# A change to a kernel

A Trainium2 kernel in raw Bass. Each change is traced through the code before it is run; then its result is given, and at the end why.

## The inputs

From the reference program:

~~~python
D_MODEL = 1024
BATCH = 1
SEQ = 1024
DEPTH = 1
DEC_BATCH = 8
DEC_SEQ = 16
PAST_LEN = 256
CHUNK = 64
QBLOCK = 128
HEAD_DIM = 64
N_HEADS = D_MODEL // HEAD_DIM
GROUP_HEADS = N_HEADS // 4
SB_HEADS = GROUP_HEADS
SWA_HEADS = GROUP_HEADS
SWA_KV_HEADS = max(1, SWA_HEADS // 2)
SWA_GROUP = SWA_HEADS // SWA_KV_HEADS
WINDOW = 128
DIFF_HEADS = GROUP_HEADS
DIFF_QK_DIM = HEAD_DIM // 2
FOX_HEADS = GROUP_HEADS
D_FF = 4 * D_MODEL
PLE_DIM = 256
NUM_BUCKETS = 32
MAX_DISTANCE = 128
T5_HEADS = SWA_HEADS + DIFF_HEADS
RMS_EPS = 1e-6
NEG_INF = -1e30
IN_WIDTHS = ((SB_HEADS * HEAD_DIM,) * 3
             + (SWA_HEADS * HEAD_DIM, SWA_KV_HEADS * HEAD_DIM, SWA_KV_HEADS * HEAD_DIM)
             + (DIFF_HEADS * HEAD_DIM,) * 3
             + (FOX_HEADS * HEAD_DIM,) * 3
             + (FOX_HEADS,))
D_IN = sum(IN_WIDTHS)
kernel_name = "hybrid_streaming_encoder_step"
_drawn_inputs = setup_inputs
def setup_inputs(seed: int = 0) -> dict:
    key = jax.random.key(seed)
    ks = jax.random.split(key, 26)
    nrm = lambda k, shape, sc: jax.random.normal(k, shape, jnp.float32) * sc
    wk = min(WINDOW, PAST_LEN)
    return {
        "x_prompt": nrm(ks[0], (BATCH, SEQ, D_MODEL), 1.0),
        "x_sample": nrm(ks[1], (DEC_BATCH, DEC_SEQ, D_MODEL), 1.0),
        "cache_a_kv": nrm(ks[2], (DEPTH, DEC_BATCH, PAST_LEN, 2, SB_HEADS, HEAD_DIM), 1.0),
        "cache_b_kv": nrm(ks[3], (DEPTH, DEC_BATCH, wk, 2, SWA_KV_HEADS, HEAD_DIM), 1.0),
        "cache_c_kv": nrm(ks[4], (DEPTH, DEC_BATCH, PAST_LEN, 2, DIFF_HEADS, HEAD_DIM), 1.0),
        "cache_d_kv": nrm(ks[5], (DEPTH, DEC_BATCH, PAST_LEN, 2, FOX_HEADS, HEAD_DIM), 1.0),
        "cache_d_logf": jax.nn.log_sigmoid(2.0 + nrm(ks[6], (DEPTH, DEC_BATCH, PAST_LEN, FOX_HEADS), 0.5)),
        "p_prompt": nrm(ks[7], (DEPTH, BATCH, SEQ, PLE_DIM), 1.0),
        "p_sample": nrm(ks[8], (DEPTH, DEC_BATCH, DEC_SEQ, PLE_DIM), 1.0),
        "g_attn": 1.0 + nrm(ks[9], (DEPTH, D_MODEL), 0.05),
        "w_in": nrm(ks[10], (DEPTH, D_MODEL, D_IN), D_MODEL ** -0.5),
        "b_f": 2.0 + nrm(ks[11], (DEPTH, FOX_HEADS), 0.1),
        "swa_sinks": nrm(ks[12], (DEPTH, SWA_HEADS), 0.5),
        "lam_q": nrm(ks[13], (DEPTH, 2, DIFF_QK_DIM), 0.1),
        "lam_k": nrm(ks[14], (DEPTH, 2, DIFF_QK_DIM), 0.1),
        "diff_gain": 1.0 + nrm(ks[15], (DEPTH, HEAD_DIM), 0.05),
        "rel_bias": nrm(ks[16], (NUM_BUCKETS, T5_HEADS), 0.1),
        "w_out": nrm(ks[17], (DEPTH, D_MODEL, D_MODEL), D_MODEL ** -0.5),
        "g_mlp": 1.0 + nrm(ks[18], (DEPTH, D_MODEL), 0.05),
        "w_up": nrm(ks[19], (DEPTH, D_MODEL, D_FF), D_MODEL ** -0.5),
        "w_down": nrm(ks[20], (DEPTH, D_FF, D_MODEL), D_FF ** -0.5),
        "w_ple_gate": nrm(ks[21], (DEPTH, D_MODEL, D_MODEL), D_MODEL ** -0.5),
        "w_ple_proj": nrm(ks[22], (DEPTH, PLE_DIM, D_MODEL), PLE_DIM ** -0.5),
        "g_final": 1.0 + nrm(ks[23], (D_MODEL,), 0.05),
    }
def setup_inputs(seed=0):
    import zlib
    import numpy as np
    out = dict(_drawn_inputs(seed))
    spreads = {}
    factors = {'cache_d_logf': 6.569, 'swa_sinks': 8.0, 'lam_q': 3.683, 'lam_k': 6.49, 'diff_gain': 3.221}
    for name, (base, spread) in spreads.items():
        noise = np.random.default_rng([zlib.crc32(name.encode()), seed]).standard_normal(out[name].shape)
        drawn = base * np.exp(spread * noise) if base else spread * noise
        out[name] = __import__('jax').numpy.asarray(drawn.astype(out[name].dtype))
    for name, factor in factors.items():
        out[name] = (out[name] * factor).astype(out[name].dtype)
    return out
~~~

## The kernel

This version passes the check below. Parts that the changes do not touch are left out, as marked.

~~~python
from contextlib import ExitStack
import concourse.bass as bass
from concourse import mybir
F32 = mybir.dt.float32
F32R = mybir.dt.float32r
ALU = mybir.AluOpType
ACT = mybir.ActivationFunctionType
AX = mybir.AxisListType
P = 128
D = 1024
SEQ = 1024
DEC_B, DEC_S, PAST = 8, 16, 256
TILES = (SEQ + DEC_B * DEC_S) // P
SAMPLE = TILES - 1
KD = D // P
HD = 64
# ... lines 17 to 29 left out
BAND = 384
# ... lines 31 to 39 left out
def encoder(nc, i, o):
    with ExitStack() as ctx:
        def sem(name):
            return ctx.enter_context(nc.semaphore(name))
# ... lines 44 to 46 left out
        k2 = {g: [nc.dram_tensor(f"k_turned_{g}_{n}", ((1 if g == "B" else 2) * P, TILES * P), F32).ap() for n in PARTS] for g in GROUPS}
        kc2 = {g: [nc.dram_tensor(f"k_cache_turned_{g}_{n}", ((1 if g == "B" else 2) * P, DEC_B * (P if g == "B" else PAST)), F32).ap()
                   for n in PARTS] for g in GROUPS}
        heads = nc.dram_tensor("head_rows", (TILES * P, D), F32).ap()
        toep = nc.dram_tensor("bias_rows", (8, P * BAND), F32).ap()
# ... lines 52 to 63 left out
        def w_load(sp, s, r, src, first=False):
            if not first:
                sp.wait_ge(w_lo, s - RAW + 1)
            sp.dma_start(wraw[:, r, 0:src.shape[-1]], src).then_inc(w_in[r], 16)
# ... lines 68 to 102 left out
        with ExitStack() as mem:
            def sb(name, shape, dt=F32):
                return mem.enter_context(nc.sbuf_tensor(name, shape, dt))
# ... lines 106 to 189 left out
            with nc.Block() as block:
                @block.sync
                def _(sp):
# ... lines 193 to 204 left out
                    def cache_load(x):
# ... lines 206 to 209 left out
                        src = i[f"cache_{g.lower()}_kv"][512 * y:512 * y + 512, 0:w].rearrange("(s p) c -> p s c", p=P)
                        sp.dma_start(craw[:, x % 2, :, 0:w], src).then_inc(c_in[x % 2], 16)
# ... lines 212 to 228 left out
                    for row, src in ((lq, "lam_q"), (lk, "lam_k"), (dg, "diff_gain")):
                        sp.dma_start(row[:, :], i[src].partition_broadcast(P)).then_inc(z_in, 16)
# ... lines 231 to 249 left out
                    sp.dma_start(o["d_logf_prompt"].rearrange("(t p) h -> p t h", p=P), gl[:, 0:SAMPLE, :]).then_inc(z_out, 16)
                    sp.dma_start(o["d_logf_sample"], gl[:, SAMPLE, :]).then_inc(z_out, 16)
# ... lines 252 to 260 left out
                def _(pool):
# ... lines 262 to 265 left out
                    def k_rows_out(x):
                        _, u = TURN_LIST[x]
                        f = u[1]
                        if u[0] == "k" and x + 1 == k_turned(f):
# ... lines 270 to 272 left out
                            if g == "B":
                                nc.gpsimd.dma_start(o["b_kv_prompt"][:, 0:P], krow[:, SAMPLE - 1, :]).then_inc(st_k, 16)
                                nc.gpsimd.dma_start(o["b_kv_sample"].rearrange("(b n) c -> b n c", b=DEC_B)[:, P - DEC_S:P, 0:P],
                                                    krow[:, SAMPLE, :]).then_inc(st_k, 16)
                            else:
                                nc.gpsimd.dma_start(o[f"{g.lower()}_kv_prompt"].rearrange("(t p) c -> p t c", p=P)[:, :, own],
                                                    krow[:, 0:SAMPLE, :]).then_inc(st_k, 16)
                                nc.gpsimd.dma_start(o[f"{g.lower()}_kv_sample"][:, own], krow[:, SAMPLE, :]).then_inc(st_k, 16)
# ... lines 281 to 293 left out
                def _(act):
                    def square(t):
# ... lines 296 to 298 left out
                        nc.scalar.activation(xn[:, t % 2, :], xr[:, t % 2, :], ACT.Square, accum_out=ss[:, t:t + 1]).then_inc(sq, 1)
                        act.wait_ge(ms_d, t + 1)
                        nc.scalar.activation(rm[:, t:t + 1], ms[:, t:t + 1], ACT.Sqrt).then_inc(rm_d, 1)
                    def gates():
# ... lines 303 to 305 left out
                        nc.scalar.activation(ga[:, :, :], ga[:, :, :], ACT.Exp, scale=-1.0).then_inc(z_a, 1)
                        act.wait_ge(z_a, 2)
                        nc.scalar.activation(ga[:, :, :], ga[:, :, :], ACT.Ln, bias=1.0).then_inc(z_a, 1)
# ... lines 309 to 352 left out
                    def qk_out(m):
# ... lines 354 to 356 left out
                        for part, src in enumerate((stage_hi(m), stage_lo(m))):
                            act.dma_start(dst[part][P * pair:P * pair + P, GT * n:GT * n + GT], src.bitcast(F32)).then_inc(st_q[m % 2], 16)
# ... lines 359 to 385 left out
                    for t in range(TILES):
                        if t == 4:
                            gates()
                        if t == 8:
                            act.wait_ge(l_v, 2)
                            nc.scalar.activation(lam[:, 2:4], lam[:, 0:2], ACT.Exp).then_inc(l_a, 1)
                        values_hi(TILES + t, FIRST_V2 + t, 512)
                @block.vector
                def _(dve):
                    def scale(t):
                        dve.wait_ge(sq, t + 1)
                        nc.vector.tensor_scalar(ms[:, t:t + 1], ss[:, t:t + 1], 1.0 / D, EPS, ALU.mult, ALU.add).then_inc(ms_d, 1)
# ... lines 398 to 459 left out
                    nc.vector.tensor_tensor(new[:, :, :], msk[:, C_BK4:C_END].rearrange("p (b h) -> p b h", b=DEC_B),
                                            gl[:, SAMPLE, :].unsqueeze(1).broadcast_to((P, DEC_B, 4)), ALU.mult).then_inc(z_v, 1)
# ... lines 462 to 466 left out
                    for n, (src, dst) in enumerate(((fp, fps), (fs[:, :], fss[:, :]))):
                        dve.wait_ge(z_v, 6)
                        nc.vector.tensor_tensor_scan(dst, src, src, 0.0, ALU.add, ALU.min).then_inc(z_v, 1)
# ... lines 470 to 484 left out
                def _(pe):
                    def gate_rows():
                        pe.wait_ge(z_in, 112)
                        pe.wait_ge(z_v, 3)
                        for t in range(SAMPLE):
# ... lines 490 to 495 left out
                    def gate_columns():
                        pe.wait_ge(z_v, 8)
                        for t in range(SAMPLE):
                            nc.tensor.transpose(pc[:, 4 * t:4 * t + 4], fps[:, t * P:(t + 1) * P], ident[0:4, 0:4])
                        pe.wait_ge(z_v, 9)
                        nc.tensor.matmul(pc[:, 4 * SAMPLE:4 * TILES], fsb[:, :], msk[0:32, C_QH:C_QH + 4], start=True, stop=True).then_inc(z_pe, 1)
# ... lines 502 to 539 left out
                    def turn_bank(x):
# ... lines 541 to 551 left out
                        for y, src in enumerate(srcs):
                            last = nc.tensor.transpose(TP[x % 2][:, y * P:(y + 1) * P], src, ident)
# ... lines 554 to 595 left out
        with ExitStack() as mem:
            def sb(name, shape, dt=F32):
                return mem.enter_context(nc.sbuf_tensor(name, shape, dt))
            W = 1024
            vr, vc = sb("v_rows", [P, 2, TILES, P]), sb("v_cache_rows", [P, 2, 16, P])
            qt = [sb(f"q_turned_{n}", [P, 2, TILES * P], F32R) for n in ("straight", "crossed")]
            kt = sb("k_turned", [P, 2, TILES * P], F32R)
# ... lines 603 to 607 left out
            ident_r = sb("ident_rounded", [P, P], F32R)
# ... lines 609 to 612 left out
            pr = [sb(f"probs{x}", [P, W]) for x in range(4)]
# ... lines 614 to 619 left out
            st_ = sb("stats", [P, 64])
            S = [mem.enter_context(nc.psum_tensor(f"scores{x}", [P, W], F32)) for x in range(2)]
            TB = [mem.enter_context(nc.psum_tensor(f"turns{x}", [P, 512], F32)) for x in range(3)]
            OP = mem.enter_context(nc.psum_tensor("outs", [P, 512], F32))
# ... lines 624 to 626 left out
            NAMES = {
                "job_in0": "loads of the even head", "job_in1": "loads of the odd head",
                "small_in0": "biases, gates and scalars of the even head", "small_in1": "of the odd head",
                "ks_in0": "cached keys of the even head", "ks_in1": "cached keys of the odd head",
                "turned": "PE: a bank of transposes is full", "v_in0": "loads of the values of a pair of heads of A or C",
                "v_in1": "the same of B or D", "spread": "GpSimd: the sample's queries and new keys are spread",
                "read0": "bank 0 is evacuated", "read1": "bank 1", "read2": "bank 2",
                "s_full": "PE: a unit's scores are in PSUM",
                "a_abs": "A: |z|", "a_exp": "A: exp(-|z|)", "a_ln": "A: ln(1 + exp(-|z|))",
                "a_sp": "A: softplus(z)", "a_sum": "A: summed from the newest key back",
                "a_logw": "A: log weights, the scores have been read", "a_ready": "A: weights can be transposed",
                "b_max": "B: negated row maximum without the sink", "m_ready": "B, C, D: a unit's negated row maximum",
                "e_ready": "B, C, D: a unit's exponentials, its scores have been read",
                "b_sink": "B: the sink's exponential",
                "c_recip": "C: 1 / the second map's row sum", "c_lam": "C: the second map's factor",
                "f_gates": "D: the sample's gates, queries less keys", "f_ready": "D: with their mask", "f_scores": "D: scores with gates",
                "c_ready": "C: weights can be transposed",
                "bd_ready": "GpSimd: the sample's weights for new keys, spread", "ot_full": "PE: the sample's output, turned",
                "ot_read": "it is in SBUF", "o_full": "PE: a tile's output is in PSUM", "o_read": "it is in SBUF",
                "o_sum": "B: row sum with the sink", "o_recip": "B, C, D: 1 / row sum",
                "n_sq": "C: squared outputs", "n_sum": "C: their sums", "n_mean": "C: mean squares", "n_ln": "C: their logs",
                "n_rstd": "C: 1 / rms", "n_scaled": "C: outputs scaled by it", "n_done": "C: the head's output is normed",
                "bias_near": "B: the negated sink; C: the sample's bias", "bias_sum": "B, C: a head's near bias with its mask",
                "bias_hi": "B, C: its high part", "bias_ready": "B, C: a head's bias tiles",
                "stored0": "an even head's output is stored", "stored1": "an odd head's",
            }
            q = {name: sem("att_" + name) for name in NAMES}
            JOBS = [(g, h) for pair in ("AB", "CD") for h in range(4) for g in pair]
            NT = TILES * len(JOBS)
            def group(i):
                return JOBS[i // TILES][0]
            def odd(i):
                return i // TILES % 2
            def value_buf(i):
                return GROUPS.index(group(i)) % 2
            def is_sample(i):
                return i % TILES == SAMPLE
            def cached(g):
                return 1 if g == "B" else 2
            def gated(i):
                return group(i) == "D" and not is_sample(i)
            def keys(i):
                n = P * (i % TILES + 1)
                if is_sample(i):
                    return P * cached(group(i)) + DEC_S
                return min(n, 2 * P) if group(i) == "B" else n
            def blocks(i):
                return cached(group(i)) + 1 if is_sample(i) else keys(i) // P
            def first_block(i):
                return i % TILES - keys(i) // P + 1
            UNITS = [(i, m) for i in range(NT) for m in range(2 if group(i) == "C" else 1)]
# ... lines 678 to 689 stand in the diff
                return sum(group(x) in groups for x, _ in UNITS[:u])
            ORDER = []
            for i_ in range(NT):
                ORDER += [("tile", i_, b) for b in range(0, blocks(i_), 4)]
            WHERE = {c: n for n, c in enumerate(ORDER)}
            def loads(g):
                return 12 if g == "C" else 6
            def small_loads(g):
                return {"A": 0, "B": 10, "C": 10, "D": 2 + DEC_B}[g]
            def nth(job):
                return sum(g == JOBS[job][0] for g, _ in JOBS[:job])
            def pairs_loaded(job):
# ... lines 702 to 706 left out
            def cache_loads(g):
                return 4 if g == "C" else 2
            def after(eng, name, k):
                if k > 0:
                    eng.wait_ge(q[name], k)
            def wait_read(eng, n):
                after(eng, f"read{n % 3}", n // 3 + 1)
            def wait_tile_turned(eng, i):
                last = WHERE[("tile", i, 4 * ((blocks(i) - 1) // 4))] + 1 if i >= 0 else 0
                after(eng, "turned", last)
            def wait_weights(eng, i):
                g = group(i)
                if g in "AC":
                    name = "a_ready" if g == "A" else "c_ready"
                    after(eng, name, tiles_before(i, g) + 1)
                else:
                    after(eng, "e_ready", units_before(UNIT[(i, 0)], "BCD") + 1)
            def unit_at(name, i, m):
                return units_before(UNIT[(i, m)], "BCD") + 1
            def weight_buffers(i):
                x = 2 * (i % 2)
                return (x, x + 1) if group(i) in "AC" else (x + i // 2 % 2,)
            def wait_weights_free(eng, i):
                wait_tile_turned(eng, max((k for k in range(i) if set(weight_buffers(k)) & set(weight_buffers(i))), default=-1))
            def probs(i):
                return pr[weight_buffers(i)[0]]
# ... lines 733 to 738 left out
            def banks(i, scalar):
                every = list(range(0, blocks(i), 4))
                by_scalar = every if group(i) != "A" else every[:-1]
                return by_scalar if scalar else [b for b in every if b not in by_scalar]
            def evacuate_tile(eng, copy, i):
                for b in banks(i, eng is nc.scalar):
                    n = WHERE[("tile", i, b)]
# ... lines 746 to 748 left out
                    copy(pt[i % 2][:, b * P:b * P + k], TB[n % 3][:, 0:k]).then_inc(q[f"read{n % 3}"], 1)
            with nc.Block() as block:
                @block.sync
                def _(sp):
                    def body():
                        for job, (g, h) in enumerate(JOBS):
                            j, e = h // 2, h % 2
                            x = job % 2
                            kvh = j if g == "B" else h
# ... lines 758 to 760 left out
                            if g in "BC":
                                hb = h + (4 if g == "C" else 0)
                                src = toep[bass.ds(hb, 1), 127:127 + P * (BAND - 1)].rearrange("o (p c) -> (o p) c", p=P)
                                sp.dma_start(bi[:, x, :], src[:, 0:2 * P]).then_inc(small, 16)
                                src = toep[bass.ds(hb, 1), 127:127 + DEC_S * (BAND - 1)].rearrange("o (p c) -> (o p) c", p=DEC_S)
                                for b in range(DEC_B):
                                    sp.dma_start(bs[b * DEC_S:(b + 1) * DEC_S, x, 0:P + DEC_S], src[:, 0:P + DEC_S]).then_inc(small, 16)
                                src = i["rel_bias"][15, bass.ds(hb, 1)] if g == "C" else i["swa_sinks"][bass.ds(h, 1)]
                                sp.dma_start(hs[:, x:x + 1], src.partition_broadcast(P)).then_inc(small, 16)
                            if g == "D":
# ... lines 771 to 775 left out
                            for m in range(HD // half):
                                of_q, at_hi, at_lo = bass.ds(HD * h + half * m, half), 2 * half * m, 2 * half * m + half
                                of_k = bass.ds(HD * kvh + half * m, half)
                                if job == 0:
                                    for cols, loaded in ((slice(0, 512), first_in), (slice(512, TILES * P), done)):
                                        for part, to in ((0, at_hi), (1, at_lo)):
                                            sp.dma_start(kt[to:to + half, x, cols].bitcast(F32), k2[g][part][of_k, cols]).then_inc(loaded, 16)
# ... lines 783 to 786 left out
                                for part, to in ((0, at_hi), (1, at_lo)):
                                    sp.dma_start(kt[to:to + half, x, :].bitcast(F32), k2[g][part][of_k, :]).then_inc(done, 16)
# ... lines 789 to 791 left out
                            if e == 0:
                                v, nb = GROUPS.index(g) % 2, DEC_B * cached(g)
                                w = HD if g == "B" else P
                                cache = i[f"cache_{g.lower()}_kv"]
                                vcol = 128 if g == "B" else 256
# ... lines 797 to 808 left out
                def _(pool):
                    pool.wait_ge(a_set, 4)
                    pool.sem_inc(pool_passed, 1)
                    def spread_new(job):
                        s = job * TILES + SAMPLE
                        n = keys(s)
# ... lines 815 to 819 left out
                    def spread_operands(job):
# ... lines 821 to 830 left out
                        nc.gpsimd.tensor_copy(ks[:, e, :, n:n + DEC_S], by_sequence(kt[:, e, SEQ:SEQ + P])).then_inc(q["spread"], 1)
                    def norm(job):
# ... lines 833 to 837 left out
                        nc.gpsimd.tensor_tensor(x, x, st_[:, 52:52 + TILES].unsqueeze(2).broadcast_to((P, TILES, HD)), ALU.mult).then_inc(q["n_scaled"], 1)
                        after(pool, "n_scaled", e + 1)
                        nc.gpsimd.tensor_tensor(x, x, dg[:, :].unsqueeze(1).broadcast_to((P, TILES, HD)), ALU.mult).then_inc(q["n_done"], 1)
                    def body():
                        spread_operands(0)
                        for job in range(len(JOBS)):
# ... lines 844 to 846 left out
                            if JOBS[job][0] == "C":
# ... lines 848 to 850 left out
                def _(act):
                    nc.scalar.preload_act_table_set("natural_log_exp_and_others")
                    def softplus(i):
                        k = tiles_before(i, "A") + 1
                        b, z = pr[weight_buffers(i)[1]][:, 0:keys(i)], score(i, 0)[:, 0:keys(i)]
                        after(act, "s_full", UNIT[(i, 0)] + 1)
                        if i >= 2 and group(i - 2) != "A":
# ... lines 858 to 860 left out
                        nc.scalar.activation(b, b, ACT.Exp, scale=-1.0).then_inc(q["a_exp"], 1)
                        after(act, "a_exp", k)
                        nc.scalar.activation(b, b, ACT.Ln, bias=1.0).then_inc(q["a_ln"], 1)
                    def stick_weights(i):
                        after(act, "a_logw", tiles_before(i, "A") + 1)
                        wait_weights_free(act, i)
                        nc.scalar.activation(probs(i)[:, 0:keys(i)], cs[i % 2][:, 0:keys(i)], ACT.Exp).then_inc(q["a_ready"], 1)
                    def exponentials(i):
                        g, x, n = group(i), i % 2, keys(i)
                        for m in range(2 if g == "C" else 1):
                            mx, sm = (24 + 2 * x + m, 28 + 2 * (i % 4) + m) if g == "C" else (x, 8 + i % 4)
                            src = probs(i) if gated(i) else score(i, m)
# ... lines 873 to 883 stand in the diff
                        after(act, "n_ln", e + 1)
                        nc.scalar.activation(st_[:, 52:52 + TILES], st_[:, 52:52 + TILES], ACT.Exp, scale=-0.5).then_inc(q["n_rstd"], 1)
                    def store(job):
                        (g, h), x = JOBS[job], job % 2
                        if g == "C":
                            after(act, "n_done", nth(job) + 1)
                        else:
                            after(act, "o_read", TILES * (job + 1))
                        act.dma_start(heads[:, 256 * GROUPS.index(g) + HD * h:256 * GROUPS.index(g) + HD * h + HD].rearrange("(t p) d -> p t d", p=P),
                                      ob[:, x, :, :]).then_inc(q[f"stored{x}"], 16)
                    def body():
                        softplus(0)
                        for s in range(NT + 4):
                            if 1 <= s <= NT and group(s - 1) == "A":
                                stick_weights(s - 1)
                            g = group(s) if s < NT else None
                            if 2 <= s < NT + 2:
# ... lines 901 to 904 left out
                            if g == "C":
                                exponentials(s)
                            if g in ("B", "D"):
                                exponentials(s)
                            if s + 1 < NT and group(s + 1) == "A":
                                softplus(s + 1)
                            if s >= 7 and is_sample(s - 7) and group(s - 7) == "C":
                                norm(nth((s - 7) // TILES))
                            late = 9 if s >= 9 and group(s - 9) == "C" and is_sample(s - 9) else 4
                            if s >= late and is_sample(s - late) and (group(s - late) == "C") == (late == 9):
# ... lines 915 to 921 left out
                def _(dve):
                    nc.vector.tensor_copy(ident_r[:, :], ident).then_inc(a_set, 1)
# ... lines 924 to 927 left out
                    def sample_gates(job):
                        e = job % 2
                        small_loaded(dve, job)
                        nc.vector.tensor_scalar(bs[:, e, :], bs[:, e, :], fq[:, e, SAMPLE:TILES], -1.0, ALU.subtract, ALU.mult).then_inc(q["f_gates"], 1)
# ... lines 932 to 934 left out
                    def bias(job):
# ... lines 936 to 938 left out
                        m = C_BM if g == "B" else C_CM
                        if g == "B":
# ... lines 941 to 951 left out
                    def stick_breaking(i):
                        n, x, k = keys(i), i % 2, tiles_before(i, "A")
                        b, c, z = pr[weight_buffers(i)[1]][:, 0:n], cs[x][:, 0:n], score(i, 0)[:, 0:n]
# ... lines 955 to 959 left out
                        after(dve, "a_sum", k + 1)
                        nc.vector.tensor_tensor(c, z, c, ALU.subtract).then_inc(q["a_logw"], 1)
                    def maximum(i):
                        g, x, n = group(i), i % 2, keys(i)
                        for m in range(2 if g == "C" else 1):
                            u = UNIT[(i, m)]
                            col = 24 + 2 * x + m if g == "C" else x
                            after(dve, "s_full", u + 1)
                            src = score(i, m)
                            if gated(i):
                                wait_weights_free(dve, i)
                                src = probs(i)
# ... lines 972 to 983 stand in the diff
                        dve.wait_ge(q["e_ready"], unit_at("e_ready", i, 1))
                        nc.vector.reciprocal(st_[:, 16 + x:17 + x], st_[:, sum1:sum1 + 1]).then_inc(q["c_recip"], 1)
                    def map_factor(i):
                        x, sum0 = i % 2, 28 + 2 * (i % 4)
                        after(dve, "c_recip", tiles_before(i, "C") + 1)
                        nc.vector.scalar_tensor_tensor(st_[:, 18 + x:19 + x], st_[:, sum0:sum0 + 1], lam[:, 1:2], st_[:, 16 + x:17 + x],
                                                       ALU.mult, ALU.mult).then_inc(q["c_lam"], 1)
                    def combine(i):
                        x, n = i % 2, keys(i)
                        p0, p1 = pr[2 * x][:, 0:n], pr[2 * x + 1][:, 0:n]
# ... lines 994 to 1000 stand in the diff
                            col = 44 + i % 4
                            after(dve, "o_sum", tiles_before(i, "B") + 1)
                        else:
                            col = 28 + 2 * (i % 4) if group(i) == "C" else 8 + i % 4
                            dve.wait_ge(q["e_ready"], unit_at("e_ready", i, 0))
                        nc.vector.reciprocal(st_[:, 48 + i % 4:49 + i % 4], st_[:, col:col + 1]).then_inc(q["o_recip"], 1)
                    def out(i):
                        g, e, t, x = group(i), odd(i), i % TILES, i % 2
                        dst, src = ob[:, e, t, :], OP[:, HD * x:HD * (x + 1)]
                        after(dve, "o_full", i + 1)
                        if t == 0:
                            after(dve, f"stored{e}", 16 * (i // TILES // 2))
                        if g == "A":
                            nc.vector.tensor_copy(dst, src).then_inc(q["o_read"], 1)
                            return
                        after(dve, "o_recip", tiles_before(i, "BCD") + 1)
                        nc.vector.tensor_scalar(dst, src, st_[:, 48 + i % 4:49 + i % 4], None, ALU.mult).then_inc(q["o_read"], 1)
                    def norm(e):
                        ssq = st_[:, 52:52 + TILES]
                        after(dve, "n_sq", e + 1)
                        nc.vector.tensor_reduce(ssq, osq[:, :, :], AX.X, ALU.add).then_inc(q["n_sum"], 1)
                        after(dve, "n_sum", e + 1)
                        nc.vector.tensor_scalar(ssq, ssq, 1.0 / HD, EPS, ALU.mult, ALU.add).then_inc(q["n_mean"], 1)
                    def body():
                        for s in range(NT + 4):
                            of_c = 1 <= s <= NT and group(s - 1) == "C"
                            g_out = group(s - 3) if 3 <= s < NT + 3 else None
                            a_out = g_out == "A" and not is_sample(s - 3)
                            if 2 <= s < NT + 2 and group(s - 2) == "A":
# ... lines 1030 to 1045 stand in the diff
                                combine(s - 1)
                            if 3 <= s < NT + 3 and not a_out:
                                out(s - 3)
                            nxt = s // TILES + 1
                            if s % TILES == 7 and nxt < len(JOBS) and JOBS[nxt][0] != "A":
                                (sample_gates if JOBS[nxt][0] == "D" else bias)(nxt)
                            if s >= 6 and is_sample(s - 6) and group(s - 6) == "C":
                                norm(nth((s - 6) // TILES))
                    body()
                    for k in range(RAW):
                        split_lo(B_OUT, k)
                @block.tensor
                def _(pe):
# ... lines 1059 to 1061 left out
                    def added(i):
                        g, e, n = group(i), odd(i), keys(i)
                        if is_sample(i) and g == "D":
                            return [(0, ident, bs[:, e, :])]
                        if g in "AD":
                            if is_sample(i):
                                return [(n - DEC_S, ident, msk[:, C_TSA:C_TSA + DEC_S])]
                            m = 0 if g == "A" else P
                            return [(n - P, ident_r[:, :], tri_r[:, m:m + P])]
# ... lines 1071 to 1073 left out
                        if n - w < 512 < n:
                            return [(c, ident_r[:, :], part[:, e, x:x + P]) for c, x in ((n - w, 0), (512, P)) for part in (bih, bil)]
                        return [(n - w, ident_r[:, :], part[:, e, 2 * P - w:2 * P]) for part in (bih, bil)]
                    def scores(i):
                        g, e, t, n, job = group(i), odd(i), i % TILES, keys(i), i // TILES
                        if i == 0:
                            pe.wait_ge(first_in, 16 * 6)
                        if (i == 4 if job == 0 else t == 0):
                            job_loaded(pe, job)
                        if t == 0:
                            if g in "BC":
                                after(pe, "bias_ready", of_bias(job) + 1)
                            if g == "D":
                                after(pe, "f_ready", nth(job) + 1)
                        if is_sample(i):
                            after(pe, "spread", 3 * (job + 1))
                            after(pe, f"ks_in{e}", 16 * sum(cache_loads(JOBS[x][0]) for x in range(e, job + 1, 2)))
                        maps = range(2 if g == "C" else 1)
                        n_own = {m: (slice(HD * m, HD * m + HD) if g == "C" else slice(0, P)) for m in maps}
                        befores = [score_before(UNIT[(i, m)]) for m in maps]
                        for x in befores:
                            if x < 0:
                                after(pe, "e_ready", 0)
                            elif group(UNITS[x][0]) == "A":
                                after(pe, "a_logw", tiles_before(UNITS[x][0], "A") + 1)
                            elif x == max(befores):
                                pe.wait_ge(q["e_ready"], unit_at("e_ready", *UNITS[x]))
                        if is_sample(i):
                            for b in range(DEC_B):
                                for part in range(2):
                                    for m in maps:
                                        own = n_own[m]
                                        nc.tensor.matmul(score(i, m)[:, 0:n], qz[part][own, e, P * b:P * (b + 1)], ks[own, e, b, 0:n],
                                                         start=(b, part) == (0, 0), stop=False, skip_group_check=True)
                        else:
                            k0 = P * first_block(i)
                            for c in range(0, n, 512):
                                w = min(512, n - c)
                                for part in range(2):
                                    for m in maps:
                                        own = n_own[m]
                                        nc.tensor.matmul(score(i, m)[:, c:c + w], qt[part][own, e, P * t:P * (t + 1)],
                                                         kt[own, e, k0 + c:k0 + c + w], start=part == 0, stop=False, skip_group_check=True)
                        for m in maps:
                            for c, unit_, mat in added(i):
                                last = nc.tensor.matmul(score(i, m)[:, c:c + mat.shape[-1]], unit_, mat, start=False, stop=True, skip_group_check=True)
                            last.then_inc(q["s_full"], 1)
# ... lines 1121 to 1124 left out
                    def turn_tile(i):
                        wait_weights(pe, i)
                        src = probs(i)
                        for b in range(0, blocks(i), 4):
                            n = WHERE[("tile", i, b)]
                            wait_read(pe, n - 3)
                            for y in range(b, min(b + 4, blocks(i))):
                                block_src = src[:, y * P:(y + 1) * P]
                                if is_sample(i) and y == cached(group(i)):
                                    after(pe, "bd_ready", i // TILES + 1)
                                    block_src = bd[:, :]
                                last = nc.tensor.transpose(TB[n % 3][:, (y - b) * P:(y - b + 1) * P], block_src, ident)
                            last.then_inc(q["turned"], 1)
                    def values(i):
                        e, nb, c = value_buf(i), blocks(i), cached(group(i))
                        own = slice(0, HD) if group(i) == "B" else slice(HD * (JOBS[i // TILES][1] % 2), HD * (JOBS[i // TILES][1] % 2) + HD)
                        w = pt[i % 2]
                        dst = OP[:, HD * (i % 2):HD * (i % 2 + 1)]
                        for b in range(0, nb, 4):
                            wait_read(pe, WHERE[("tile", i, b)])
                        after(pe, "o_read", i)
                        if i % TILES == 0 and JOBS[i // TILES][1] % 2 == 0:
                            after(pe, f"v_in{e}", 32 * pairs_loaded(i // TILES))
                        if not is_sample(i):
                            for y in range(nb):
                                last = nc.tensor.matmul(dst, w[:, y * P:(y + 1) * P], vr[:, e, first_block(i) + y, own], start=y == 0, stop=y == nb - 1)
                            last.then_inc(q["o_full"], 1)
                            return
                        o_t = OP[0:HD, P:2 * P]
                        nc.tensor.matmul(o_t, vr[:, e, SAMPLE, own], w[:, c * P:(c + 1) * P], start=True, stop=False, skip_group_check=True)
                        for b in range(DEC_B):
                            for y in range(c):
                                last = nc.tensor.matmul(o_t[:, DEC_S * b:DEC_S * (b + 1)], vc[:, e, b * c + y, own],
# ... lines 1158 to 1174 stand in the diff
        XT = ctx.enter_context(ExitStack())
        WH[1] = XT.enter_context(nc.sbuf_tensor("w_hi_odd_b", [P, SLOTS, 512], F32R))
        WL[1] = XT.enter_context(nc.sbuf_tensor("w_lo_odd_b", [P, SLOTS, 512], F32R))
        XH = XT.enter_context(nc.sbuf_tensor("xt2_hi", [P, TILES, KD, P], F32R))
        XL = XT.enter_context(nc.sbuf_tensor("xt2_lo", [P, TILES, KD, P], F32R))
        H = XT.enter_context(nc.sbuf_tensor("h_rows", [P, TILES, D], F32))
        h_add = sem("h_added")
        with ExitStack() as mem:
            def sb(name, shape, dt=F32):
                return mem.enter_context(nc.sbuf_tensor(name, shape, dt))
            hr = sb("head_rows_in", [P, 2, D])
            xr = sb("residual_rows", [P, 2, 512])
            hn = sb("h_normed", [P, 2, D])
            gB = sb("g_mlp_rows", [P, D])
# ... lines 1189 to 1196 left out
            with nc.Block() as block:
# ... lines 1198 to 1220 left out
                def _(act):
# ... lines 1222 to 1229 left out
                    for t in range(TILES):
# ... lines 1231 to 1233 left out
                        nc.scalar.activation(hn[:, t % 2, :], H[:, t, :], ACT.Square, accum_out=sts[:, 0, t:t + 1]).then_inc(sq, 1)
# ... lines 1235 to 1240 left out
                def _(dve):
# ... lines 1242 to 1256 left out
                    for t in range(TILES):
# ... lines 1258 to 1261 left out
                        nc.vector.tensor_scalar(sts[:, 1, t:t + 1], sts[:, 0, t:t + 1], 1.0 / D, EPS, ALU.mult, ALU.add).then_inc(mean, 1)
# ... lines 1263 to 1301 left out
        with ExitStack() as mem:
            def sb(name, shape, dt=F32):
                return mem.enter_context(nc.sbuf_tensor(name, shape, dt))
# ... lines 1305 to 1310 left out
            DN = [mem.enter_context(nc.psum_tensor(f"down{x}", [P, D], F32)) for x in range(2)]
# ... lines 1312 to 1320 left out
            with nc.Block() as block:
                @block.sync
                def _(sp):
                    def body(b, odd, first, last):
# ... lines 1325 to 1331 left out
                def _(pool):
# ... lines 1333 to 1336 left out
                    own = slice(V_COL["B"], V_COL["B"] + P)
# ... lines 1338 to 1355 left out
                def _(act):
                    def hidden(b, odd, g, f, first):
                        n, h = unit(b, g, f), (g + odd) % 2
# ... lines 1359 to 1366 left out
                    def body(b, odd, first, last):
                        for f in range(FT):
                            hidden(b, odd, 0, f, first)
                        for k in range(4):
                            split_down(b, k, True, first)
                        hidden(b, odd, 1, 0, first)
                        for f in range(1, FT):
# ... lines 1374 to 1376 left out
                            hidden(b, odd, 1, f, first)
                        for f in range(FT):
                            hidden(b, odd, 2, f, first)
# ... lines 1380 to 1464 left out
        with ExitStack() as mem:
            def sb(name, shape, dt=F32):
                return mem.enter_context(nc.sbuf_tensor(name, shape, dt))
# ... lines 1468 to 1485 left out
            with nc.Block() as block:
# ... lines 1487 to 1504 left out
                def _(act):
# ... lines 1506 to 1510 left out
                    def final(t):
                        act.wait_ge(h_d, TILES + t + 1)
                        nc.scalar.activation(TP[:, :], H[:, t, :], ACT.Square, accum_out=sts[:, 0, t:t + 1]).then_inc(sq, 1)
# ... lines 1514 to 1533 left out
                def _(dve):
# ... lines 1535 to 1537 left out
                    def final(t):
                        dve.wait_ge(sq, t + 1)
                        nc.vector.tensor_scalar(sts[:, 1, t:t + 1], sts[:, 0, t:t + 1], 1.0 / D, EPS, ALU.mult, ALU.add).then_inc(mean, 1)
# ... lines 1541 to 1649 left out
~~~

## The check

Each version is built for the chip and then run in the instruction-level simulator with its race detector on. The run must end, and the outputs must be finite and agree with the reference within bounds. A version can fail by a data race, a semaphore race, a deadlock, NaN or inf, wrong values, a read of memory that it has not written, or a refusal by the build. The simulator fills memory that was never written with NaN and refuses most reads of bytes that still belong to an earlier tile. The race detector takes semaphore waits and drains, with what follows from them, as order. Queue order serves between TensorE's matmuls and transposes, except in the row-tile case below; on another engine it does not order a compute instruction's write after an earlier compute instruction's read, whatever the distance. It also counts as data races, when nothing orders them, two engines on one PSUM bank and 32-partition quadrant, reads included; two matmuls from different row tiles of one tiling mode into one bank and quadrant; and two Pool instructions in which different Q7 cores both read or both write the same 16 partitions, the cores being counted from each operand's start partition. A wait on an engine's compute instruction covers its earlier compute instructions. Most reads of SBUF or PSUM bytes last written under another tensor's name are refused, padding included.

## Change 1, to the kernel above

~~~diff
--- before.py
+++ after.py
@@ -678,12 +678,15 @@
             UNIT = {u: n for n, u in enumerate(UNITS)}
             def halves(u):
                 i, _ = UNITS[u]
-                return (0, 1) if keys(i) > 512 or group(i) != "C" else (u // 2 % 2,)
+                return (0, 1) if keys(i) > 512 else (u // 2 % 2,)
             def score(i, m):
                 u = UNIT[(i, m)]
                 return S[u % 2][:, 512 * halves(u)[0]:]
             def score_before(u):
                 return max((x for x in range(u % 2, u, 2) if set(halves(x)) & set(halves(u))), default=-1)
+            def scores_two_ahead(i):
+                return keys(i) <= 512 and all(x < 0 or UNITS[x][0] <= i - 3
+                                              for x in (score_before(UNIT[(i, m)]) for m in range(2 if group(i) == "C" else 1)))
             def tiles_before(i, groups):
                 return sum(group(x) in groups for x in range(i))
             def units_before(u, groups):
@@ -873,11 +876,11 @@
                             act.wait_ge(q["m_ready"], unit_at("m_ready", i, m))
                             if m == 0:
                                 wait_weights_free(act, i)
+                            nc.scalar.activation(pr[weight_buffers(i)[m]][:, 0:n], src[:, 0:n], ACT.Exp, bias=st_[:, mx:mx + 1],
+                                                 accum_out=st_[:, sm:sm + 1]).then_inc(q["e_ready"], 1)
                             if g == "B":
                                 nc.scalar.activation(st_[:, 12 + i % 4:13 + i % 4], hs[:, odd(i):odd(i) + 1], ACT.Exp,
                                                      bias=st_[:, mx:mx + 1]).then_inc(q["b_sink"], 1)
-                            nc.scalar.activation(pr[weight_buffers(i)[m]][:, 0:n], src[:, 0:n], ACT.Exp, bias=st_[:, mx:mx + 1],
-                                                 accum_out=st_[:, sm:sm + 1]).then_inc(q["e_ready"], 1)
                     def norm(e):
                         after(act, "n_mean", e + 1)
                         nc.scalar.activation(st_[:, 52:52 + TILES], st_[:, 52:52 + TILES], ACT.Ln).then_inc(q["n_ln"], 1)
@@ -972,12 +975,15 @@
                                 nc.vector.scalar_tensor_tensor(src[:, 0:n], score(i, m)[:, 0:n], fq[:, odd(i), i % TILES:i % TILES + 1], cs[odd(i)][:, 0:n],
                                                                ALU.add, ALU.subtract).then_inc(q["f_scores"], 1)
                                 after(dve, "f_scores", sum(gated(y) for y in range(i + 1)))
+                            if g == "D" and i >= 2 and group(i - 2) == "D":
+                                after(dve, "e_ready", unit_at("e_ready", i - 2, 0))
                             if g != "B":
                                 nc.vector.tensor_reduce(st_[:, col:col + 1], src[:, 0:n], AX.X, ALU.max, negate=True).then_inc(q["m_ready"], 1)
                             else:
                                 nc.vector.tensor_reduce(st_[:, 40 + i % 4:41 + i % 4], src[:, 0:n], AX.X, ALU.max, negate=True).then_inc(q["b_max"], 1)
                     def maximum_with_sink(i):
                         after(dve, "b_max", tiles_before(i, "B") + 1)
+                        after(dve, "b_sink", tiles_before(i - 1, "B"))
                         nc.vector.tensor_tensor(st_[:, i % 2:i % 2 + 1], st_[:, 40 + i % 4:41 + i % 4], nhs[:, odd(i):odd(i) + 1], ALU.min).then_inc(q["m_ready"], 1)
                     def sum1_reciprocal(i):
                         x, sum1 = i % 2, 29 + 2 * (i % 4)
@@ -994,7 +1000,7 @@
                         after(dve, "c_lam", tiles_before(i, "C") + 1)
                         nc.vector.scalar_tensor_tensor(p0, p1, st_[:, 18 + x:19 + x], p0, ALU.mult, ALU.add).then_inc(q["c_ready"], 1)
                     def sum_with_sink(i):
-                        dve.wait_ge(q["e_ready"], unit_at("e_ready", i, 0))
+                        after(dve, "b_sink", tiles_before(i, "B") + 1)
                         nc.vector.tensor_tensor(st_[:, 44 + i % 4:45 + i % 4], st_[:, 8 + i % 4:9 + i % 4], st_[:, 12 + i % 4:13 + i % 4], ALU.add).then_inc(q["o_sum"], 1)
                     def sum_reciprocal(i):
                         if group(i) == "B":
@@ -1030,16 +1036,16 @@
                                 evacuate_tile(nc.vector, nc.vector.tensor_copy, s - 2)
                             if a_out:
                                 out(s - 3)
+                            if s < NT:
+                                (stick_breaking if group(s) == "A" else maximum)(s)
+                            if s < NT and group(s) == "B":
+                                maximum_with_sink(s)
                             if g_out == "B":
                                 sum_with_sink(s - 3)
-                            if s < NT:
-                                (stick_breaking if group(s) == "A" else maximum)(s)
                             if of_c:
                                 sum1_reciprocal(s - 1)
                             if g_out in ("B", "C", "D"):
                                 sum_reciprocal(s - 3)
-                            if s < NT and group(s) == "B":
-                                maximum_with_sink(s)
                             if of_c:
                                 map_factor(s - 1)
                             if of_c:
@@ -1158,17 +1164,28 @@
                                                         w[:, y * P + DEC_S * b:y * P + DEC_S * (b + 1)], start=False,
                                                         stop=(b, y) == (DEC_B - 1, c - 1), skip_group_check=True)
                         last.then_inc(q["ot_full"], 1)
+                    def keep_moving(i):
+                        g, t = group(i), i % TILES
+                        wide = 4 <= t < SAMPLE
+                        n = WHERE[("tile", i, 0)]
+                        wait_read(pe, n - 3)
+                        for _ in range({"A": 3 if t >= 3 else 1, "B": 2, "C": 7 if wide else 3, "D": 0}[g]):
+                            nc.tensor.matmul(TB[n % 3][:, :], ident_r[:, :], kt[:, odd(i), 0:512], start=True, stop=True, skip_group_check=True)
                     def body():
                         scores(0)
                         for s in range(NT + 2):
-                            if s + 1 < NT:
+                            if s + 1 < NT and (s == 0 or not scores_two_ahead(s + 1)):
                                 scores(s + 1)
                             if 1 <= s <= NT:
                                 turn_tile(s - 1)
+                            if s + 2 < NT and scores_two_ahead(s + 2):
+                                scores(s + 2)
                             if s >= 3 and is_sample(s - 3):
                                 turn_back(s - 3)
                             if s >= 2:
                                 values(s - 2)
+                            if 3 <= s < NT:
+                                keep_moving(s)
                         turn_back(NT - 1)
                     body()
         both.close()
~~~

### Trace

1. Hunks in order.
 - `halves`: a unit of any group with at most 512 keys takes one half of `S[u % 2]`, chosen by `u // 2 % 2`. `scores_two_ahead` is new.
 - ACT `exponentials`: the sink's exponential now follows the main one (`st_` columns 12+, `hs`, `mx`).
 - DVE `maximum`: D waits `e_ready` of tile i-2. `maximum_with_sink` waits `b_sink`.
 - DVE `sum_with_sink`: waits `b_sink` instead of `e_ready`.
 - DVE body: maxima move ahead of `sum_with_sink`.
 - PE: `keep_moving` writes `TB[n % 3]` and reads `ident_r` and `kt`. Some `scores` are issued a step earlier.

2. Do the halves share a PSUM bank? `S` is [128, 1024] fp32, 4 KiB per partition. Half 1 starts at element 512, byte 2048, which is one bank of 512 fp32 in the Trainium skill's PSUM page. The widest narrow unit holds 512 columns and a sample of A holds 272, so each stays in its own bank. A `start` clears bits only in its own bank.

3. Does `score_before` protect reuse when it returns only the newest overlapping unit?
 - Narrow u and u-2 take opposite halves, so the predecessor is u-4, or u-2 if that one is wide.
 - A wide A tile t=4 has u-2 = A2 and u-4 = A0. Waiting for A2's `a_logw`, a DVE increment, covers A0's.
 - D tile 4 follows D2 and D0, both through `e_ready` on ACT.
 - B tile 1 after A: u-2 = A8 lies in the other half and u-4 = A6 is wide, so `a_logw` of A6 is taken. A8 itself waited for A6.
 - No wide unit follows narrow units of two release kinds.

4. Is each `scores` issued exactly once and in order? Step 0 issues 1, then perhaps 2. Step s issues s+1 only if it was not two ahead, and later s+2. A two-ahead tile was taken at s-1 and skipped at s. Order stays rising, so `UNIT + 1` on `s_full` remains valid. The last early one is s = NT-3.

5. Can the early issue deadlock? The condition `UNITS[x][0] <= i - 3` means tile s-1 at most when i = s+2. `turn_tile(s - 1)` just before already waits for that tile's weights.
 - B8 is two ahead (predecessor B4), so at t=6 PE waits `spread`. The printed Pool work for this job needs its loads; the order in lines 844-846 is left out.
 - A8 and D8 follow a wide u-2, so they are not early.
 - C0 at i=72 is early at s=70 (t=7) and waits `bias_ready`. DVE runs `bias(nxt)` at the end of its step with t=7, which needs `o_full` of s-3 = 67, from PE step 69, and `s_full` of 70, already issued. No cycle.

6. A formerly had `s_full(i)` imply `a_logw(i-2)`; now it implies only i-4 for narrow tiles. Are `pr[2x+1]` and `cs[x]` reused too soon?
 - ACT at step i-1 runs `stick_weights(i-2)`, whose first line waits `a_logw` of i-2, before `softplus(i)`. That closes the overwrite of `b`.
 - For `cs[i % 2]`, the chain `a_ln(i)` on ACT comes after the read in `stick_weights(i-2)`; a wait on it covers the earlier instruction. The wait on `a_ln` before the write would sit in lines 955-959, left out, but DVE cannot use `b` without it.

7. `st_` columns 0 and 1: who reads before the overwrite?
 - B tile i writes column i%2. Readers for i-2 are both exponentials; the later is the sink. `tiles_before(i - 1, "B")` counts B tiles through i-2, so the new wait is exact. For the first tile of a job it equals all earlier B tiles.
 - D tile i waits `unit_at("e_ready", i - 2, 0)`, which is exact.
 - C columns 24+: narrow C has u-4 = tile i-2, same map, awaited in `scores`, so `s_full` carries it.

8. `st_` columns 8+, 12+, 40+, 44+.
 - 40+i%4: the reader for i-4 increments `m_ready`; `scores(i)` waits `e_ready` of i-4, behind it. Covered.
 - 8+ and 12+: ACT tile i waits `m_ready(i)`, and `sum_with_sink(i-4)` ran on DVE at step i-1, earlier. Covered despite the reorder.
 - 44+: `out(i-4)` waits `o_recip` at step i-1, before `sum_with_sink(i)` at i+3.
 - `sum_with_sink` waiting `tiles_before + 1` on `b_sink` also covers the earlier main exponential and its row sum.

9. `keep_moving(s)`: n is the first bank of tile s, and turns so far end at n-1. `wait_read(pe, n - 3)` gives the evacuation of the bank's last content; s=3 has n=3, so bank 0's first read. That content belongs to tile s-2 or earlier, which `values(s - 2)` already awaited, so no new cycle. `turn_tile(s)` overwrites the junk later on PE. The operands are F32R SBUF tensors already used in matmuls, with 128 partitions and 512 columns, one bank.

10. Is `kt[:, odd(i), 0:512]` written? At s=3 of job 0, `scores(0)` and `scores(4)` have already waited for the whole load. In later jobs `scores` at t=0 waited. All 128 rows are filled by the hi and lo halves.

11. May the load for job+2 overwrite `kt` under `keep_moving` of the sample tile? That read has no increment of its own; it comes after the sample's `s_full` but before its `turned` (PE step s+1) and `o_full`. The load's guard lies in lines 758-760, left out. A guard on `turned` or output covers it; one on the sample's `s_full` would not.

12. The same guard protects `hs`, now read after `e_ready`. A guard on `o_read` covers it, through `o_sum` and `b_sink`. A guard on `turned` alone would not. The printed lines decide neither.

13. Weighing: every printed chain closes, including those the narrower halves loosened. The riskiest new access is the sink's read of `mx` after `e_ready`, closed by `after(dve, "b_sink", tiles_before(i - 1, "B"))`. What remains is a possible race on `kt` or `hs` against the job loads, resting on unseen guards. A pass is forecast, with a data race as the alternative.

Verdict before the run: it passes the check (chance of passing: 69 in 100).

### Result

The version passed the check.

## Why change 1 passed

A near version failed with a data race:

~~~text
RaceCondition: Single-core race (core 0)
WRITE(stats) without proper synchronization with prior op READ(stats) which is Activation instruction #391, but this WRITE is only synchronized with Activation instructions through #389.
Prior Instruction I-4109 : ACT Activation out=[dt.float32@stats_set+13:[[64, 128], [1, 1]]] in=[dt.float32@head_scalar_set+1:[[2, 128], [1, 1]], dt.float32@stats_set+1:[[64, 128], [1, 1]], 1, 0] func=ActivationFunctionType.Exp  update:S[att_b_sink]++1
[cut]
~~~

From that version to this one:

~~~diff
--- before.py
+++ after.py
@@ -976,4 +976,6 @@
                                                                ALU.add, ALU.subtract).then_inc(q["f_scores"], 1)
                                 after(dve, "f_scores", sum(gated(y) for y in range(i + 1)))
+                            if g == "D" and i >= 2 and group(i - 2) == "D":
+                                after(dve, "e_ready", unit_at("e_ready", i - 2, 0))
                             if g != "B":
                                 nc.vector.tensor_reduce(st_[:, col:col + 1], src[:, 0:n], AX.X, ALU.max, negate=True).then_inc(q["m_ready"], 1)
@@ -982,4 +984,5 @@
                     def maximum_with_sink(i):
                         after(dve, "b_max", tiles_before(i, "B") + 1)
+                        after(dve, "b_sink", tiles_before(i - 1, "B"))
                         nc.vector.tensor_tensor(st_[:, i % 2:i % 2 + 1], st_[:, 40 + i % 4:41 + i % 4], nhs[:, odd(i):odd(i) + 1], ALU.min).then_inc(q["m_ready"], 1)
                     def sum1_reciprocal(i):
~~~

The easiest place to break was `stats` column `i % 2`. For B, `maximum_with_sink(i)` overwrites the bias that both ACT exponentials of tile i-2 read.

In the passing kernel, non-C units took both halves, so `scores(i)` waited for `e_ready` of i-2. The sink's exponential stood before the main one, so that wait covered both reads.

This version removes both protections. Narrow units alternate halves, so for two narrow B tiles `score_before` gives u-4. The sink now runs after the `e_ready` increment.

The line that holds is `after(dve, "b_sink", tiles_before(i - 1, "B"))`. It counts B tiles through i-2, so i = 11 waits for 1, tile 9's sink, the last reader of column 1.

The near version lacked that line. Its message names an ACT `Exp` reading `stats_set+1`, writing `stats_set+13` and updating `att_b_sink`: the sink's exponential. It says the write is ordered only through #389, not #391. The writer is not named; likely it is `maximum_with_sink` two tiles on. The rule, from the check, is that a write on one engine needs semaphore order after an earlier read on another engine. The D wait on `e_ready` of i-2 guards the same columns for D; no run shows its removal alone.

On a chip. No chip run of this version is shown, and a pass in the simulator leaves that open.

The trace in hindsight. The forecast was right. Step 7 decided it: it found the sink to be the later reader and counted the wait as exact. Step 4's last line is false, though harmless: the guard `s + 2 < NT` reaches s = NT-3, but the tile there is the last job's D8, which step 5 rightly calls not early; the last early issue is that job's D3, at s = NT-8. Step 6 overstates when it says "for narrow tiles": A8 is narrow too, but its u-2 is the wide A6, so its `s_full` still implies `a_logw` of i-2. The near run confirms that this column was the live risk, though step 13 ranked it first only by reasoning. Steps 11 and 12 rested on left-out load guards for `kt` and `hs`; the pass settles that the simulator's detector found no race there, without showing which line orders them. Step 5 (`spread`) and step 6 (lines 955-959) also leaned on unseen lines, and the pass leaves no deadlock or race there in the simulated run.

To carry over. When a change narrows which earlier unit a buffer wait covers, or moves a read behind the increment that used to cover it, check each small column reused every two tiles for a wait on its last reader.
